# A change to a kernel

A Trainium2 kernel in Tile for eight cores. Each change is traced through the code before it is run; then its result is given, and at the end why.

## The inputs

From the reference program:

~~~python
D_MODEL = 1024
BATCH = 1
SEQ = 512
DEPTH = 2
GRID_W = 64
CTX_LEN = 256
Q_BLOCK = 128
ROPE_THETA = 10000.0
EPS = 1e-6
N_MOD = 6
N_BRANCH = 3
CONV_DIM = 512
CONV_WIDTH = 31
MLA_HEADS = 8
MLA_Q_RANK = 384
MLA_KV_RANK = 256
MLA_NOPE = 64
MLA_ROPE = 32
MLA_V = 64
MLA_QK = MLA_NOPE + MLA_ROPE
GQA_HEADS = 8
GQA_KV_HEADS = 2
GQA_HEAD_DIM = 64
GQA_GROUP = GQA_HEADS // GQA_KV_HEADS
D_FF = 2816
FFN_CONV_WIDTH = 3
MLA_SCALE = MLA_QK ** -0.5
GQA_SCALE = GQA_HEAD_DIM ** -0.5
SECTION_WIDTHS = (2 * CONV_DIM, MLA_Q_RANK, MLA_KV_RANK, MLA_ROPE,
                  GQA_HEADS * GQA_HEAD_DIM, GQA_KV_HEADS * GQA_HEAD_DIM, GQA_KV_HEADS * GQA_HEAD_DIM,
                  N_BRANCH * D_MODEL)
IN_COLS = 2 * CONV_DIM + MLA_Q_RANK + MLA_KV_RANK + MLA_ROPE + (GQA_HEADS + 2 * GQA_KV_HEADS) * GQA_HEAD_DIM + N_BRANCH * D_MODEL
kernel_name = 'hybrid_conv_mla_gqa_dit_trunk'
~~~

The reference program's inputs, by name, type and shape, before any split over the cores:

~~~text
x: bfloat16 [1, 512, 1024]
c: bfloat16 [1, 1024]
ctx: bfloat16 [1, 256, 1024]
c_ctx: bfloat16 [1024]
w_mod: bfloat16 [2, 1024, 6144]
b_mod: bfloat16 [2, 6144]
g_norm1: bfloat16 [2, 1024]
g_norm2: bfloat16 [2, 1024]
w_in: bfloat16 [2, 1024, 5536]
b_gate: bfloat16 [2, 3072]
conv_dw_w: bfloat16 [2, 31, 512]
conv_dw_b: bfloat16 [2, 512]
conv_ln_g: bfloat16 [2, 512]
conv_ln_b: bfloat16 [2, 512]
w_conv_out: bfloat16 [2, 512, 1024]
g_q_a: bfloat16 [2, 384]
w_q_b: bfloat16 [2, 384, 768]
g_kv_a: bfloat16 [2, 256]
w_kv_b: bfloat16 [2, 256, 1024]
g_mla_q: bfloat16 [2, 96]
g_mla_k: bfloat16 [2, 96]
w_mla_o: bfloat16 [2, 512, 1024]
g_gqa_q: bfloat16 [2, 64]
g_gqa_k: bfloat16 [2, 64]
w_gqa_o: bfloat16 [2, 512, 1024]
w_out: bfloat16 [2, 1024, 1024]
w_up: bfloat16 [2, 1024, 5632]
ffn_dw_w: bfloat16 [2, 3, 5632]
ffn_dw_b: bfloat16 [2, 5632]
w_down: bfloat16 [2, 2816, 1024]
~~~

## The kernel

This version passes the check below. Parts that the changes do not touch are left out, as marked.

~~~python
import ml_dtypes
import numpy as np
import concourse.bass as bass
from concourse import mybir
AF = mybir.ActivationFunctionType
ALU = mybir.AluOpType
AX = mybir.AxisListType
BF = mybir.dt.bfloat16
F32 = mybir.dt.float32
F16 = mybir.dt.float16
FR = mybir.dt.float32r
EIGHT = ("core_a", "core_b", "hbm")
EPS = 1e-6
FB = (128, 128, 96)
# ... lines 15 to 31 left out
def build_consts():
# ... lines 33 to 35 left out
    sel[64:128, 1] = 1.0
    rows = np.repeat(np.arange(8), 64).astype(np.float32)
    cols = np.tile(np.arange(64), 8).astype(np.float32)
    own = np.zeros((8, 96, 192), np.float32)
    own[:, :32, 0:32] = 1.0
    own[:, :32, 64:128] = 1.0
# ... lines 42 to 55 stand in the diff
        K(tc, ins, outs, es).run()
class K:
    def __init__(self, tc, ins, outs, es):
        self.tc, self.nc, self.ins, self.outs = tc, tc.nc, ins, outs
        self.const = es.enter_context(tc.sbuf_pool(name="const", bufs=1))
        self.wp = es.enter_context(tc.sbuf_pool(name="wts", bufs=1))
        self.ex = es.enter_context(tc.sbuf_pool(name="exch", bufs=1))
        self.wk = es.enter_context(tc.sbuf_pool(name="work", bufs=1))
        self.wk2 = es.enter_context(tc.sbuf_pool(name="work2", bufs=2))
# ... lines 65 to 72 stand in the diff
        self.view = {}
    def big(self, dtype=F32):
        return self.pb.tile([128, 512], F32, name="big", tag="big")
    def small(self, dtype=F32, cols=512):
        return self.pb.tile([128, cols], dtype, name="sml", tag="big")
    def dst(self, name, shape, dtype=F16):
        if name not in self.dsts:
            self.dsts[name] = self.ex.tile(shape, dtype, name=name)
        return self.dsts[name]
    def gather(self, out, in_, pat, rearr=False, sizes=None):
        cc = self.cc
        sem = cc.sems[self.nsem]
        self.nsem += 1
        kw = {"rearrange": pat, "sizes": sizes} if rearr else {"repeat": pat}
        inc = cc.remote_dma_broadcast_einops(out, in_, remote_sem=sem, **kw)
        cc.wait_inc(sem, inc, acquire=[out])
    def rsq(self, out, ssq, scale, n, P=128):
        nc = self.nc
        v = self.wk2.tile([128, 32], F32, name="rsqv")
        nc.vector.tensor_scalar(v[0:P, 0:n], ssq, scale, EPS, ALU.mult, ALU.add)
        nc.gpsimd.tensor_tensor(out, v[0:P, 0:n], self.nhalf[0:P, 0:n], ALU.pow)
    def setup(self):
        nc, ins, const = self.nc, self.ins, self.const
# ... lines 96 to 100 left out
        self.ident = self.c1[:, 0:128]
# ... lines 102 to 104 left out
        self.identh = const.tile([128, 128], F16, name="identh")
# ... lines 106 to 110 left out
        self.nhalf = const.tile([128, 32], F32, name="nhalf")
# ... lines 112 to 114 left out
        self.ones = const.tile([128, 1], BF, name="ones")
# ... lines 116 to 122 left out
        xin = self.wk.tile([128, 6, 128], BF, name="xin")
# ... lines 124 to 129 left out
        pt = self.small(BF, 1024)
# ... lines 131 to 133 left out
        th = const.tile([128, 16], F32, name="thc")
        nc.scalar.activation(th[:], self.p1[:, 0:16], AF.Tanh, scale=0.5)
        sc = const.tile([128, 16], F32, name="scf")
        nc.vector.scalar_tensor_tensor(sc[:], th[:], 1.0, self.p1[:, 0:16], ALU.add, ALU.mult)
        self.sc = const.tile([128, 8, 2, 2], BF, name="sc")
        scv = sc[:].rearrange("p (s k) -> p k s", s=2)
# ... lines 140 to 153 stand in the diff
    def load_wmod(self, l, between=lambda: None):
        nc, ins = self.nc, self.ins
        w = self.wp.tile([128, 8, 768], BF, name="w_mod", tag="modup")
        if l:
            self.hold(w)
        src = ins["w_mod"][l].rearrange("(k p) c -> p k c", p=128)
        for k in range(0, 8, 2):
            nc.sync.dma_start(out=w[:, k:k + 2, :], in_=src[:, k:k + 2, :])
            between()
        self.wmod[l] = w
# ... lines 164 to 168 left out
    def param_loads(self):
        nc, ins, const, pid = self.nc, self.ins, self.const, self.pid
# ... lines 171 to 176 left out
        self.own = const.tile([96, 192], F32, name="own")
        yield
        ld(out=self.own[:], in_=self.do[bass.ds(pid, 1), :, :].rearrange("a p c -> (a p) c"))
        for nm, c0, w in (("g_mla_q", 0, 96), ("g_mla_k", 96, 96), ("g_gqa_q", 192, 64), ("g_gqa_k", 256, 64)):
# ... lines 181 to 186 left out
        for i, nm in enumerate(("conv_dw_b", "conv_ln_g", "conv_ln_b")):
# ... lines 188 to 194 left out
        nc, const = self.nc, self.const
        pt = self.small(BF, 1024)
# ... lines 197 to 204 left out
        on = const.tile([1, 96], BF, name="onerow")
# ... lines 206 to 211 left out
        nc, const = self.nc, self.const
        for br, P in (("m", 97), ("g", 65)):
# ... lines 214 to 217 left out
        for S in (self.C, self.X):
# ... lines 219 to 221 left out
    def P(self, l, nm, i=0, half=False, P=128):
        c = {"bg": 3 * l + i, "dwb": 6 + l, "lng": 8 + l, "lnb": 10 + l, "qa": 12 + 3 * l + i, "kva": 18 + 2 * l + i,
             "fw": 22 + i + 6 * l, "fb": 58 + i + 2 * l}[nm]
        t = self.p2h if half else self.p2
        return t[0:P, c:c + 1]
    def mods(self, l):
        nc = self.nc
        w = self.wmod[l]
        ps = self.small()
        for k in range(8):
            for b in range(6):
                nc.tensor.matmul(ps[:, 4 * b:4 * b + 4], w[:, k, 128 * b:128 * b + 128], self.sc[:, k].rearrange("p a s -> p (a s)"), start=(k == 0 and b == 0), stop=(k == 7 and b == 5))
        pay = self.wk.tile([128, 6, 2], F32, name="modpay")
        bm = self.p1[:, 16 + 6 * l:22 + 6 * l]
        pv = ps[:, 0:24].rearrange("p (b a s) -> p b a s", a=2, s=2)
        nc.vector.tensor_tensor(pay[:], pv[:, :, 0, :], bm.unsqueeze(2).to_broadcast([128, 6, 2]), ALU.add)
        nc.vector.tensor_tensor(pay[:], pv[:, :, 1, :], pay[:], ALU.add)
        allm = self.dst(f"modall{l}", [128, 8, 12], F32)
        self.gather(allm[:], pay[:].rearrange("p b s -> p (b s)"), "R p f -> S p R f")
        if not hasattr(self, "vpid"):
            self.vpid = nc.vector.partition_id()
        m = self.const.tile([128, 6, 2], F32, name=f"mod{l}")
        view = allm[:].rearrange("p r f -> p (r f)").rearrange("p (j r s) -> p j r s", r=8, s=2)
        nc.vector.tensor_copy(m[:].unsqueeze(2), view[:, :, bass.ds(self.vpid, 1), :])
        A = self.const.tile([128, 2, 2], F32, name=f"modA{l}")
        for i, (j, g) in enumerate(((1, 28), (4, 30))):
            nc.vector.tensor_scalar(A[:, i, :], m[:, j, :], 1.0, self.p1[:, g + l:g + l + 1], ALU.add, ALU.mult)
        g1h = self.const.tile([128, 2], F32, name=f"g1h{l}")
        nc.vector.tensor_scalar(g1h[:], m[:, 2, :], 0.5, None, ALU.mult)
        self.mod[l] = m, A, g1h
# ... lines 252 to 259 left out
        nc, ins = self.nc, self.ins
# ... lines 261 to 273 left out
        glu = self.wtile("w_glu", [128, 8, 128], hold)
# ... lines 275 to 277 left out
        nc, ins, pid = self.nc, self.ins, self.pid
        g = self.wtile("w_gate", [128, 8, 384])
# ... lines 280 to 284 left out
        wo = self.wtile("w_o", [128, 8, 128])
        nc.sync.dma_start(out=wo[0:64], in_=ins["w_mla_o"][l].rearrange("(k p) c -> p k c", p=64))
        nc.sync.dma_start(out=wo[64:128], in_=ins["w_gqa_o"][l].rearrange("(k p) c -> p k c", p=64))
        wout = self.wtile("w_out", [128, 8, 128])
        nc.sync.dma_start(out=wout[:], in_=ins["w_out"][l].rearrange("(k p) c -> p k c", p=128))
    def weights_d(self, l):
        nc, ins, pid = self.nc, self.ins, self.pid
        up = self.wtile("w_up", [128, 8, 2, 352], True, "modup")
        src = ins["w_up"][l].rearrange("(k p) c -> p k c", p=128)
        for k in range(0, 8, 4):
            for h in range(2):
                nc.sync.dma_start(out=up[:, k:k + 4, h, :], in_=src[:, k:k + 4, bass.ds(pid * 352 + 2816 * h, 352)])
        dn = self.wtile("w_dn", [128, 3, 1024])
        for i in range(3):
            nc.sync.dma_start(out=dn[0:FB[i], i, :], in_=ins["w_down"][l, 128 * i:128 * i + FB[i], :])
    def diags(self, l):
        diag = self.W["diag"] = self.wp.tile([128, 16, 64], BF, name="diag")
        for q in range(2):
            self.nc.vector.tensor_tensor(
# ... lines 304 to 353 stand in the diff
        for nm, g0, nope, rot, c0 in (("mq", 0, 64, 32, 0), ("mk", 96, 64, 32, 0), ("gq", 192, 0, 64, 64), ("gk", 256, 0, 64, 64)):
            d = nope + rot
            g = self.gb[:, l, g0:g0 + d]
            C = self.wk.tile([96, d], F32, name="tc" + nm)
            if nope:
                nc.gpsimd.tensor_copy(C[:, 0:nope], g[:, 0:nope])
            nc.gpsimd.tensor_tensor(C[:, nope:d], g[:, nope:d], self.own[:, c0:c0 + rot], ALU.mult)
            Sn = self.wk.tile([96, rot], F32, name="ts" + nm)
            sv = Sn[:].rearrange("p (a h f) -> p a h f", a=2, h=2)
            ov = self.own[:, c0 + rot:c0 + 2 * rot].rearrange("p (a h f) -> p a h f", a=2, h=2)
# ... lines 364 to 367 left out
    def rope(self, out, src, nm, nh, nope, tab=None):
        nc = self.nc
        C, Sn = tab or self.tab[nm]
        d = C.shape[1]
        rot = d - nope
# ... lines 373 to 376 left out
        sv = Sn[:].rearrange("p (a h f) -> p a h f", a=2, h=2)
# ... lines 378 to 381 left out
    def qkv(self, l):
        nc, W = self.nc, self.W
        ht = self.dsts["ht"]
        w = W["w_lat"]
        T = 96
# ... lines 387 to 393 left out
        rs = self.wk.tile([T, 32], F32, name="rs")
        ep = self.wk.tile([T, 32], F32, name="ep")
        new = lambda nm, dt=F32, w=512: self.wkf.tile([T, w], dt, name=nm, tag="wf")
# ... lines 397 to 399 left out
        def bc(ap, h, d):
# ... lines 401 to 405 left out
        sq = new("sqk")
# ... lines 407 to 409 left out
        sq = new("sqa")
# ... lines 411 to 415 left out
        kr = self.wk.tile([T, 32], F32, name="krt")
        Ck, Sk = self.tab["mk"]
        self.rope(kr[:].unsqueeze(1), pkva[0:T, 256:288].unsqueeze(1), None, 1, 0, (Ck[:, 64:96], Sk))
        pgk = sec(1184, 256)
        vp = self.wk.tile([T, 8, 64], F16, name="vpay", tag="vpay", bufs=2)
        nc.scalar.copy(vp[:].rearrange("p (a g) c -> p a g c", a=2), pgk[0:T, 128:256].rearrange("p (a c) -> p a c", a=2).unsqueeze(2).to_broadcast([T, 2, 4, 64]))
# ... lines 422 to 428 stand in the diff
        sq = new("sqg")
        nc.scalar.activation(sq[:, 0:512], pgq[0:T, 0:512], AF.Square, scale=0.125)
        pt = self.big()
        for j in range(5):
            nc.tensor.transpose(pt[:, T * j:T * j + T], la[:, 128 * j:128 * j + 128], self.identf[0:T, 0:T])
        l32 = self.wk.tile([128, 5, T], F32, name="l32")
        lh = self.wk.tile([128, 2, 5, T], F16, name="lath")
        for c0, a, e in ((12 + 3 * l, 0, 3), (18 + 2 * l, 3, 5)):
# ... lines 437 to 463 left out
        sqs = []
        for b in range(2):
            s_ = heads(new("sqmk")[:, 0:256], 64)
            nc.scalar.activation(s_, pk[b][:, :, 0:64], AF.Square, scale=96 ** -0.5)
            sqs.append((12 + 4 * b, s_))
        vp = self.wk.tile([T, 8, 64], F16, name="vpay", tag="vpay", bufs=2)
        for b in range(2):
            nc.scalar.copy(vp[:, 4 * b:4 * b + 4, :], pk[b][:, :, 64:128])
        self.gather(self.dsts["vm"][:, :, 0:64], vp[:], "R (b p) S c -> S (R p) b c", True, dict(p=16))
# ... lines 473 to 479 stand in the diff
        nc.scalar.copy(gp[:, :, 1, :].rearrange("p (a g) c -> p a g c", a=2), ps[0:64, 0:2 * T].rearrange("p (a c) -> p a c", a=2).unsqueeze(2).to_broadcast([64, 2, 4, T]))
        for b in range(2):
            ps = self.big()
            for h in range(4):
                tr(trq, 4 * b + h, 64, ps, h)
            nc.scalar.copy(gp[:, 4 * b:4 * b + 4, 0, :], ps[0:64, 0:4 * T].rearrange("p (h c) -> p h c", h=4))
# ... lines 486 to 504 left out
        for b in range(2):
            o = heads(new("trmk", FR)[:, 0:384], 96)
            r = rs[:, 12 + 4 * b:16 + 4 * b]
            nc.vector.tensor_tensor(o[:, :, 0:64], tk[b], bc(r, 4, 64), ALU.mult)
            nc.vector.tensor_tensor(o[:, :, 64:96], kr[:].unsqueeze(1).to_broadcast([T, 4, 32]), bc(r, 4, 32), ALU.mult)
            trm2.append(o)
        for b in range(2):
            o = heads(new("trmq", FR)[:, 0:384], 96)
# ... lines 513 to 519 stand in the diff
                for h in range(4):
                    tr(src[b], h, 96, ps, h)
                dst, sv = mp[:, 4 * b:4 * b + 4, i, :], ps[0:96, 0:4 * T].rearrange("p (h c) -> p h c", h=4)
                if b:
                    nc.vector.tensor_copy(dst, sv)
                else:
                    nc.scalar.copy(dst, sv)
# ... lines 527 to 580 stand in the diff
        nc.vector.scalar_tensor_tensor(y[0:64, 15:15 + n], th[:, 0:n], 1.0, ps[0:64, 0:n], ALU.add, ALU.mult)
        nc.vector.tensor_copy(y[64:128, 14:14 + n], y[0:64, 15:15 + n])
    def conv_taps(self, l, S):
        nc, W = self.nc, self.W
        n, nh = S.n, S.nh
        y = self.y2[S.name]
# ... lines 587 to 590 left out
        yb = self.wk.tile([128, nh], F16, name="yb" + S.name)
        sq = self.wk2.tile([128, 256], BF, name="ysq")
        nc.scalar.activation(yb[:], pc[:, 0:nh], AF.Identity, bias=self.P(l, "dwb"))
        nc.scalar.activation(sq[:, 0:nh], pc[:, 0:nh], AF.Square, bias=self.P(l, "dwb"))
        st = self.small()
# ... lines 596 to 600 left out
        pay = self.wk.tile([128, 2 * S.nb], F32, name="lnpay" + S.name)
        nc.vector.tensor_copy(pay[:], st[:, 0:2 * S.nb])
        sa = self.dst("ln" + S.name, [128, 8, 2 * S.nb], F32)
        self.gather(sa[:], pay[:], "R p f -> S p R f")
        return yb
    def conv_b(self, l, S, yb):
        nc = self.nc
        n, nh, nb = S.n, S.nh, S.nb
        hb = nh // 128
# ... lines 610 to 627 stand in the diff
                for b in range(hb):
                    c = i * nb + 2 * b + hf
                    nc.tensor.matmul(bc[64 * hf:64 * hf + 64, i * nh + 128 * b:i * nh + 128 * b + 128], rb[:, c:c + 1].to_broadcast([128, 64]), self.identh, start=True, stop=True)
        t = self.wkf.tile([128, 512], F32, name="lnt", tag="wf")
        nc.vector.tensor_tensor(t[:, 0:nh], yb[:], bc[:, 0:nh], ALU.mult)
# ... lines 633 to 635 left out
        th = self.wkf.tile([128, 512], F32, name="lnth", tag="wf")
        nc.scalar.activation(th[:, 0:nh], v[:, 0:nh], AF.Tanh)
        ypay = self.wk.tile([128, nh], F16, name="ypay" + S.name)
        nc.vector.scalar_tensor_tensor(ypay[:], th[:, 0:nh], 1.0, v[:, 0:nh], ALU.add, ALU.mult)
        ya = self.dst("y" + S.name, [128, 8, nh])
# ... lines 641 to 652 stand in the diff
        n, nh = S.n, S.nh
        ya = self.dsts["y" + S.name]
        pc = [self.big(), self.big()]
        for k in range(8):
            for hf in range(2):
                sl = slice(64 * hf, 64 * hf + 64)
                nc.tensor.matmul(pc[hf][:, 0:nh], W["w_co"][sl, k, :], ya[sl, k, :], start=(k == 0), stop=(k == 7))
        u = self.wk.tile([128, n], F16, name="mu0" + S.name)
        for hf in range(2):
            nc.vector.scalar_tensor_tensor(u[:, nh * hf:nh * hf + nh], T[:, 0, nh * hf:nh * hf + nh], 1.0, pc[hf][:, 0:nh], ALU.add, ALU.mult)
# ... lines 663 to 861 stand in the diff
~~~

## The check

Each version is built for the chip and then run in the instruction-level simulator with its race detector on. The run must end, and the outputs must be finite and agree with the reference within bounds. A version can fail by a data race, a semaphore race, a deadlock, NaN or inf, wrong values, a read of memory that it has not written, or a refusal by the build. The simulator fills memory that was never written with NaN and refuses most reads of bytes that still belong to an earlier tile. Tile gives a tile its slot at its first write; tiles of one tag take their slots in the order in which the code first writes them, while other ready work may be reordered; a deadlock over slots is found when the kernel is built.

## Change 1, to the kernel above

~~~diff
--- before.py
+++ after.py
@@ -42,14 +42,19 @@
     for rot, c0 in ((32, 0), (64, 64)):
         c, s = (a.T for a in rope_tables(rot, rows, cols))
         s = s.reshape(512, 2, 2, rot // 4) * np.array([-1.0, 1.0], np.float32)[None, None, :, None]
-        own[:, 32:, c0:c0 + rot] = c.reshape(8, 64, rot)
-        own[:, 32:, c0 + rot:c0 + 2 * rot] = s.reshape(8, 64, rot)
+        for h in range(2):
+            own[:, 32 + 32 * h:64 + 32 * h, c0:c0 + rot] = c.reshape(2, 8, 32, rot)[h]
+            own[:, 32 + 32 * h:64 + 32 * h, c0 + rot:c0 + 2 * rot] = s.reshape(2, 8, 32, rot)[h]
     return (np.concatenate([eye, sel], 1).astype(ml_dtypes.bfloat16), eye, own)
 class Stream:
-    def __init__(self, name, n, nt, cond):
-        self.name, self.n, self.nt, self.cond = name, n, nt, cond
-        self.nb = n // 128
-        self.nh = n // 2
+    def __init__(self, i):
+        self.i, self.name = i, "cab"[i]
+        self.cond = 1 if i == 0 else 0
+        self.sl = slice(256 * i, 256 * i + 256)
+class Wide:
+    def __init__(self, name, a, e):
+        self.name, self.n, self.sl = name, e - a, slice(a, e)
+        self.nb, self.nh = self.n // 128, self.n // 2
 def kernel(tc, ins, outs):
     from contextlib import ExitStack
     with ExitStack() as es:
@@ -65,8 +70,8 @@
         self.wkb = es.enter_context(tc.sbuf_pool(name="workb", bufs=14))
         self.wkf = es.enter_context(tc.sbuf_pool(name="workf", bufs=8))
         self.pb = es.enter_context(tc.psum_pool(name="pbig", bufs=8))
-        self.C = Stream("c", 256, 32, 1)
-        self.X = Stream("x", 512, 64, 0)
+        self.S = [Stream(i) for i in range(3)]
+        self.C, self.X = Wide("c", 0, 256), Wide("x", 256, 768)
         self.es = es
         self.nsem = 0
         self.dsts = {}
@@ -140,14 +145,13 @@
         nc.vector.tensor_scalar(scv, scv, 0.5, None, ALU.mult)
         nc.vector.tensor_copy(self.sc[:, :, 0, :], scv)
         nc.vector.tensor_tensor(self.sc[:, :, 1, :], scv, self.sc[:, :, 0, :], ALU.subtract)
-        self.xT = {}
-        for S, b0 in ((self.C, 0), (self.X, 2)):
-            px = self.small(BF, 1024)
-            for b in range(S.nb):
-                nc.tensor.transpose(px[:, b * 128:b * 128 + 128], xin[:, b0 + b, :], self.ident)
-            xt = const.tile([128, S.n], F32, name="xT" + S.name)
-            nc.vector.tensor_copy(xt[:], px[:, 0:S.n])
-            self.xT[S.name] = xt
+        self.xT = const.tile([128, 768], F32, name="xT")
+        px = self.small(BF, 1024)
+        for b in range(6):
+            nc.tensor.transpose(px[:, b * 128:b * 128 + 128], xin[:, b, :], self.ident)
+        nc.vector.tensor_copy(self.xT[:], px[:, 0:768])
+        self.negid = const.tile([128, 128], BF, name="negid")
+        nc.gpsimd.tensor_scalar(self.negid[:], self.ident, -1.0, None, ALU.mult)
     def some_params(self, k):
         for _ in range(k):
             next(self.plg, None)
@@ -304,50 +308,79 @@
                 diag[64 * q:64 * q + 64],
                 self.ident[64 * q:64 * q + 64, 64 * q:64 * q + 64].unsqueeze(1).to_broadcast([64, 16, 64]),
                 self.p2h[64 * q:64 * q + 64, 80 + 16 * l:96 + 16 * l].unsqueeze(2).to_broadcast([64, 16, 64]), ALU.mult)
-    def norm_stats(self, S):
-        nc = self.nc
-        xt = self.xT[S.name]
+    def rstd(self, out, ssq, scale, n):
+        g = self.nc.gpsimd
+        v = self.wk2.tile([128, 2, 8], F32, name="rsv")
+        g.tensor_scalar(v[:, 0, 0:n], ssq, scale, EPS, ALU.mult, ALU.add)
+        g.tensor_tensor(v[:, 1, 0:n], v[:, 0, 0:n], self.nhalf[:, 0:n], ALU.pow)
+        g.tensor_copy(out[:, 0, 0:n], v[:, 1, 0:n])
+        g.tensor_tensor(out[:, 1, 0:n], v[:, 1, 0:n], out[:, 0, 0:n], ALU.subtract)
+    def square(self, sl, eng):
         sq = self.wkb.tile([128, 512], BF, name="sq", tag="wb")
-        nc.scalar.activation(sq[:, 0:S.n], xt[:], AF.Square)
+        n = sl.stop - sl.start
+        xs = self.xT[:, sl]
+        if eng == "act":
+            self.nc.scalar.activation(sq[:, 0:n], xs, AF.Square)
+        else:
+            self.nc.vector.tensor_tensor(sq[:, 0:n], xs, xs, ALU.mult)
+        return sq
+    def stats(self, name, sqs):
+        nc = self.nc
+        nb = sum(b for _, b in sqs)
         ps = self.small()
-        for b in range(S.nb):
-            nc.tensor.matmul(ps[:, b:b + 1], sq[:, 128 * b:128 * b + 128], self.ones[:], start=True, stop=True)
-        pay = self.wk.tile([128, S.nb], F32, name="stpay" + S.name)
-        nc.vector.tensor_copy(pay[:], ps[:, 0:S.nb])
-        st = self.dst("st" + S.name, [128, 8, S.nb], F32)
-        self.gather(st[:], pay[:], "R p f -> S p R f")
-    def bcast(self, ps, rb, n, P=128, M=128):
-        for b in range(n):
-            self.nc.tensor.matmul(ps[0:M, 128 * b:128 * b + 128], rb[:, b:b + 1].to_broadcast([128, M]), self.ident, start=True, stop=True)
-    def norm_apply(self, l, S, which):
-        nc = self.nc
-        xt = self.xT[S.name]
-        st = self.dsts["st" + S.name]
-        ssq = self.wk2.tile([128, 4], F32, name="ssq")
-        nc.vector.tensor_reduce(ssq[:, 0:S.nb], st[:].rearrange("p r b -> p b r"), AX.X, ALU.add)
-        r = self.wk2.tile([128, 4], F32, name="rbf")
-        self.rsq(r[:, 0:S.nb], ssq[:, 0:S.nb], 1.0 / 1024, S.nb)
-        rb = self.wk2.tile([128, 2, 4], BF, name="rbn")
-        nc.vector.tensor_copy(rb[:, 0, 0:S.nb], r[:, 0:S.nb])
-        nc.vector.tensor_tensor(rb[:, 1, 0:S.nb], r[:, 0:S.nb], rb[:, 0, 0:S.nb], ALU.subtract)
-        bc = self.big()
-        for b in range(S.nb):
-            for i in range(2):
-                nc.tensor.matmul(bc[:, 128 * b:128 * b + 128], rb[:, i, b:b + 1].to_broadcast([128, 128]), self.ident, start=(i == 0), stop=(i == 1))
+        c = 0
+        for sq, k in sqs:
+            for b in range(k):
+                nc.tensor.matmul(ps[:, c:c + 1], sq[:, 128 * b:128 * b + 128], self.ones[:], start=True, stop=True)
+                c += 1
+        pay = self.wk2.tile([128, 8], F32, name="stpay")
+        nc.vector.tensor_copy(pay[:, 0:nb], ps[:, 0:nb])
+        self.gather(self.dsts[name][:], pay[:, 0:nb], "R p f -> S p R f")
+    def norm_bc(self, name, nb):
+        nc = self.nc
+        ssq = self.wk2.tile([128, 8], F32, name="ssq")
+        nc.vector.tensor_reduce(ssq[:, 0:nb], self.dsts[name][:].rearrange("p r b -> p b r"), AX.X, ALU.add)
+        rb = self.wk2.tile([128, 2, 8], BF, name="rbn")
+        self.rstd(rb, ssq[:, 0:nb], 1.0 / 1024, nb)
+        bcs = []
+        for b0 in range(0, nb, 4):
+            bc = self.big()
+            for b in range(b0, min(nb, b0 + 4)):
+                for i in range(2):
+                    nc.tensor.matmul(bc[:, 128 * (b - b0):128 * (b - b0) + 128], rb[:, i, b:b + 1].to_broadcast([128, 128]), self.ident, start=(i == 0), stop=(i == 1))
+            bcs.append(bc)
+        return bcs
+    def norm1(self, l):
+        nc = self.nc
+        bcs = self.norm_bc("st", 6)
+        m, A, _ = self.mod[l]
+        for W, bc, parts in ((self.C, 0, ((0, 0),)), (self.X, 1, ((0, 1), (256, 2)))):
+            cond = 1 if W is self.C else 0
+            n = W.n
+            t = self.wkf.tile([128, 512], F32, name="nt", tag="wf")
+            for a in range(W.sl.start, W.sl.stop, 256):
+                o = a - W.sl.start
+                bp = bcs[a // 512][:, a % 512:a % 512 + 256]
+                nc.vector.scalar_tensor_tensor(t[:, o:o + 256], self.xT[:, a:a + 256], A[:, 0, cond:cond + 1], bp, ALU.mult, ALU.mult)
+            bias = m[:, 0, cond:cond + 1]
+            for o, i in parts:
+                hv = self.hpay[:, :, :, 32 * i:32 * i + 32]
+                tv = t[:, o:o + 256].rearrange("p (s c) -> p s c", s=8)
+                nc.scalar.activation(hv[:, :, 0, :], tv, AF.Identity, bias=bias)
+                nc.vector.scalar_tensor_tensor(hv[:, :, 1, :], tv, bias, hv[:, :, 0, :], ALU.add, ALU.subtract)
+        self.gather(self.dsts["ht"][:], self.hpay[:], "R p S i c -> S p R i c", True)
+        e1 = self.dsts["e1"]
+        for i in range(l, 3):
+            self.gather(e1[:, :, 256 * i:256 * i + 256], self.hpay[:, :, 0, 32 * i:32 * i + 32], "R p a c -> S p R (a c)")
+    def norm2(self, l, S):
+        nc = self.nc
+        (bc,) = self.norm_bc("st" + S.name, 2)
         t = self.wkf.tile([128, 512], F32, name="nt", tag="wf")
         m, A, _ = self.mod[l]
-        nc.vector.scalar_tensor_tensor(t[:, 0:S.n], xt[:], A[:, which, S.cond:S.cond + 1], bc[:, 0:S.n], ALU.mult, ALU.mult)
-        bias = m[:, 3 * which, S.cond:S.cond + 1]
-        if which:
-            h = self.wk.tile([128, S.n], F16, name="hown" + S.name)
-            nc.scalar.activation(h[:], t[:, 0:S.n], AF.Identity, bias=bias)
-            return h[:]
-        o = 0 if S.cond else 32
-        hv = self.hpay[:, :, :, o:o + S.nt]
-        tv = t[:, 0:S.n].rearrange("p (s c) -> p s c", s=8)
-        nc.scalar.activation(hv[:, :, 0, :], tv, AF.Identity, bias=bias)
-        nc.vector.scalar_tensor_tensor(hv[:, :, 1, :], tv, bias, hv[:, :, 0, :], ALU.add, ALU.subtract)
-        return hv[:, :, 0, :]
+        nc.vector.scalar_tensor_tensor(t[:, 0:256], self.xT[:, S.sl], A[:, 1, S.cond:S.cond + 1], bc[:, 0:256], ALU.mult, ALU.mult)
+        h = self.wk.tile([128, 256], F16, name="hown" + S.name)
+        nc.scalar.activation(h[:], t[:, 0:256], AF.Identity, bias=m[:, 3, S.cond:S.cond + 1])
+        self.gather(self.dsts["e2"][:, :, S.sl], h[:], "R p c -> S p R c")
     def rope_gains(self, l):
         nc = self.nc
         self.tab = {}
@@ -422,7 +455,7 @@
         sq = new("sqg")
         nc.scalar.activation(sq[:, 0:128], pgk[0:T, 0:128], AF.Square, scale=0.125)
         nc.vector.tensor_reduce(ms[:, 28:30], heads(sq[:, 0:128], 64), AX.X, ALU.add)
-        self.gather(self.dsts["vg"][:, :, 64:128], vp[:], "R (b p) S c -> S (R p) b c", True, dict(p=16))
+        self.gather(self.dsts["vg"][:, :, 0:64], vp[:], "R (b p) S c -> S (R p) b c", True, dict(p=16))
         tk = self.wk.tile([T, 2, 64], F32, name="tgk")
         self.rope(tk[:], heads(pgk[0:T, 0:128], 64), "gk", 2, 0)
         pgq = sec(672, 512)
@@ -473,7 +506,7 @@
         for c, s_ in sqs:
             nc.vector.tensor_reduce(ms[:, c:c + 4], s_, AX.X, ALU.add)
         yield "up"
-        gp = self.wk.tile([64, 8, 2, T], FR, name="gpay", tag="rsc")
+        gp = self.wk.tile([64, 8, 2, T], FR, name="gpay", tag="xp", bufs=2)
         ps = self.big()
         for h in range(2):
             tr(trk, h, 64, ps, h)
@@ -513,7 +546,7 @@
             nc.vector.tensor_tensor(o, tm[b], bc(rs[:, 4 + 4 * b:8 + 4 * b], 4, 96), ALU.mult)
             trm.append(o)
         yield "mla"
-        mp = self.wk.tile([96, 8, 2, T], FR, name="mlapay", tag="rsx")
+        mp = self.wk.tile([96, 8, 2, T], FR, name="mlapay", tag="xp", bufs=2)
         for i, src in ((1, trm2), (0, trm)):
             for b in range(2):
                 ps = self.big()
@@ -527,54 +560,72 @@
         self.gather(self.dsts["qkm"][0:96], mp[:], "R d S s (b p) -> S d s (b R p)", True, dict(p=16))
     def att_max(self, S, br):
         nc = self.nc
-        n, nb = S.n, S.nb
         P = 96 if br == "m" else 64
         qk = self.dsts["qk" + br]
-        q0 = 0 if S.cond else 256
-        mx = self.wk2.tile([128, 4, 2], F32, name="mx")
+        q0 = S.sl.start
         parts = ((0, 256),) if S.cond else ((0, 384), (384, 768))
-        for b in range(nb):
+        mx = self.wk2.tile([128, 2, 2], F32, name="mx")
+        nm = self.wk2.tile([128, 2], BF, name="nm", bufs=4)
+        for b in range(2):
             for j, (a, e) in enumerate(parts):
                 ps = self.big()
                 nc.tensor.matmul(ps[:, 0:e - a], qk[0:P, 0, q0 + 128 * b:q0 + 128 * b + 128], qk[0:P, 1, a:e], start=True, stop=True)
-                nc.vector.reduce_max(mx[:, b, j:j + 1], ps[:, 0:e - a], axis=AX.X)
-        nm = self.wk2.tile([128, 4], BF, name="nm")
-        if len(parts) == 2:
-            nc.vector.tensor_tensor(mx[:, 0:nb, 0], mx[:, 0:nb, 0], mx[:, 0:nb, 1], ALU.max)
-        nc.vector.tensor_scalar(nm[:, 0:nb], mx[:, 0:nb, 0], -1.0, None, ALU.mult)
+                nc.vector.reduce_max(nm[:, b:b + 1] if S.cond else mx[:, b, j:j + 1], ps[:, 0:e - a], axis=AX.X)
+        if not S.cond:
+            nc.vector.tensor_reduce(nm[:], mx[:], AX.X, ALU.max)
+        return nm
+    def att_row(self, S, br, nm):
+        nc = self.nc
+        P = 96 if br == "m" else 64
         pm = self.small()
-        for b in range(nb):
-            nc.tensor.matmul(pm[P:P + 1, 128 * b:128 * b + 128], nm[:, b:b + 1], self.ident, start=True, stop=True, tile_position=(0, P))
-        nc.scalar.copy(qk[P:P + 1, 0, q0:q0 + n], pm[P:P + 1, 0:n])
-    def att_main(self, S, br, opay):
-        nc = self.nc
-        n = S.n
+        for b in range(2):
+            nc.tensor.matmul(pm[P:P + 1, 128 * b:128 * b + 128], nm[:, b:b + 1], self.negid[:], start=True, stop=True, tile_position=(0, P))
+        nc.scalar.copy(self.dsts["qk" + br][P:P + 1, 0, S.sl], pm[P:P + 1, 0:256])
+    def att_main(self, S, br):
+        nc = self.nc
         scale = 96 ** -0.5 if br == "m" else 64 ** -0.5
         qk, va = self.dsts["qk" + br], self.dsts["v" + br]
-        q0, nk = (0, 256) if S.cond else (256, 768)
-        q = qk[:, 0, q0:q0 + n]
+        nch = 2 if S.cond else 6
         po = self.big()
-        nch = nk // 128
+        pts = []
+        def pv(b):
+            for q in range(2):
+                nc.tensor.matmul(po[:, 65 * q:65 * q + 65], pts[b][:, 128 * q:128 * q + 128], va[:, b, 0:65], start=(b == 0 and q == 0), stop=(b == nch - 1 and q == 1))
         for b in range(nch):
             ps = self.big()
-            nc.tensor.matmul(ps[:, 0:n], qk[:, 1, 128 * b:128 * b + 128], q, start=True, stop=True)
+            nc.tensor.matmul(ps[:, 0:256], qk[:, 1, 128 * b:128 * b + 128], qk[:, 0, S.sl], start=True, stop=True)
             p = self.wkb.tile([128, 512], BF, name="p", tag="wb")
-            nc.scalar.activation(p[:, 0:n], ps[:, 0:n], AF.Exp, scale=scale)
-            nc.tensor.matmul(po[:, 0:n], va[:, b, :], p[:, 0:n], start=(b == 0), stop=(b == nch - 1))
-        o0, s0 = (0, 64) if br == "m" else (64, 0)
-        rc = self.wkf.tile([128, 512], F32, name="rc", tag="wf")
-        nc.vector.reciprocal(rc[o0:o0 + 64, 0:n], po[s0:s0 + 64, 0:n])
-        perm = lambda ap: ap.rearrange("p (b r t) -> p b r t", r=8, t=16)
-        nc.vector.tensor_tensor(opay[o0:o0 + 64, :].rearrange("p (r b t) -> p b r t", r=8, t=16),
-                                perm(po[o0:o0 + 64, 0:n]), perm(rc[o0:o0 + 64, 0:n]), ALU.mult)
+            nc.scalar.activation(p[:, 0:256], ps[:, 0:256], AF.Exp, scale=scale)
+            pts.append(p)
+            if b >= 2:
+                pv(b - 2)
+        for b in range(max(0, nch - 2), nch):
+            pv(b)
+        return po
+    def att_norm(self, po):
+        nc = self.nc
+        ov = po[:, 0:130].rearrange("p (q d) -> p q d", d=65)
+        rc = self.wk2.tile([128, 2, 1], F32, name="rc")
+        nc.vector.reciprocal(rc[:], ov[:, :, 64:65])
+        o = self.wk2.tile([128, 2, 64], F16, name="onorm", bufs=3)
+        nc.vector.tensor_tensor(o[:], ov[:, :, 0:64], rc[:].to_broadcast([128, 2, 64]), ALU.mult)
+        return o
+    def att_out(self, S, br, o, opay):
+        nc = self.nc
+        o0 = 0 if br == "m" else 64
+        pt = self.small(F16, 1024)
+        for q in range(2):
+            nc.tensor.transpose(pt[o0:o0 + 64, 128 * q:128 * q + 128], o[:, q, :], self.identh[:])
+        nc.scalar.copy(opay[o0:o0 + 64, :].rearrange("p (r b t) -> p b r t", r=8, t=16),
+                       pt[o0:o0 + 64, 0:256].rearrange("p (b r t) -> p b r t", r=8, t=16))
     def proj(self, ps, w, c0, M, h, n):
         for k in range(8):
             self.nc.tensor.matmul(ps[0:M, 0:n], w[:, k, c0:c0 + M], h[:, k, :], start=(k == 0), stop=(k == 7))
-    def conv_glu(self, l, S, h):
+    def conv_glu(self, l, S):
         nc, W = self.nc, self.W
         n, nh = S.n, S.nh
         ps = self.big()
-        self.proj(ps, W["w_glu"], 0, 128, h, n)
+        self.proj(ps, W["w_glu"], 0, 128, self.dsts["e1"][:, :, S.sl], n)
         th = self.wkb.tile([64, 512], F16, name="gth", tag="wb")
         nc.scalar.activation(th[:, 0:n], ps[64:128, 0:n], AF.Tanh, scale=0.5)
         y = self.y2[S.name]
@@ -610,18 +661,18 @@
         sa = self.dsts["ln" + S.name]
         s = self.wk2.tile([128, 8], F32, name="lns")
         nc.vector.tensor_reduce(s[:, 0:2 * nb], sa[:].rearrange("p r b -> p b r"), AX.X, ALU.add)
-        mu = self.wk2.tile([128, 4], F32, name="lnmu")
-        nc.vector.tensor_scalar(mu[:, 0:nb], s[:, 0:nb], -1.0 / 512, None, ALU.mult)
-        mq = self.wk2.tile([128, 4], F32, name="lnmq")
-        nc.vector.tensor_tensor(mq[:, 0:nb], mu[:, 0:nb], mu[:, 0:nb], ALU.mult)
-        va = self.wk2.tile([128, 4], F32, name="lnva")
-        nc.vector.scalar_tensor_tensor(va[:, 0:nb], s[:, nb:2 * nb], 1.0 / 512, mq[:, 0:nb], ALU.mult, ALU.subtract)
-        nc.vector.tensor_scalar(va[:, 0:nb], va[:, 0:nb], 0.0, None, ALU.max)
-        r = self.wk2.tile([128, 4], F32, name="lnr")
-        self.rsq(r[:, 0:nb], va[:, 0:nb], 1.0, nb)
+        g = nc.gpsimd
+        v = self.wk2.tile([128, 4, 4], F32, name="lnv4")
+        mu, mq, va, r = (v[:, k, 0:nb] for k in range(4))
+        g.tensor_scalar(mu, s[:, 0:nb], -1.0 / 512, None, ALU.mult)
+        g.tensor_tensor(mq, mu, mu, ALU.mult)
+        g.tensor_scalar(va, s[:, nb:2 * nb], 1.0 / 512, None, ALU.mult)
+        g.tensor_tensor(va, va, mq, ALU.subtract)
+        g.tensor_scalar(va, va, 0.0, EPS, ALU.max, ALU.add)
+        g.tensor_tensor(r, va, self.nhalf[:, 0:nb], ALU.pow)
         rb = self.wk2.tile([128, 8], F16, name="lnrb")
-        nc.vector.tensor_copy(rb[:, 0:nb], r[:, 0:nb])
-        nc.vector.tensor_tensor(rb[:, nb:2 * nb], r[:, 0:nb], mu[:, 0:nb], ALU.mult)
+        g.tensor_copy(rb[:, 0:nb], r)
+        g.tensor_tensor(rb[:, nb:2 * nb], r, mu, ALU.mult)
         bc = self.big()
         for i in range(2):
             for hf in range(2):
@@ -641,12 +692,12 @@
         self.gather(ya[:], ypay[:], "R p c -> S p R c")
     def gate_tile(self, S):
         return self.wk.tile([128, 3, S.n], F16, name="gate" + S.name, tag="gate" + S.name)
-    def gates(self, l, S, h, T, blocks=(0, 1, 2)):
+    def gates(self, l, S, T, blocks=(0, 1, 2)):
         nc = self.nc
         n = S.n
         for b in blocks:
             ps = self.big()
-            self.proj(ps, self.W["w_gate"], 128 * b, 128, h, n)
+            self.proj(ps, self.W["w_gate"], 128 * b, 128, self.dsts["e1"][:, :, S.sl], n)
             nc.scalar.activation(T[:, b, :], ps[:, 0:n], AF.Tanh, scale=0.5, bias=self.P(l, "bg", b, True))
     def merge_a(self, l, S, T):
         nc, W = self.nc, self.W
@@ -663,199 +714,216 @@
         return u
     def merge(self, l, S, T, u0):
         nc, W = self.nc, self.W
-        n = S.n
-        oa = self.view["o" + S.name]
-        u = [u0] + [self.wkb.tile([128, 512], F16, name=f"mu{i}", tag="wb") for i in range(2)]
+        oa = self.dsts["e2"]
+        u = [self.wkb.tile([128, 512], F16, name=f"mu{i}", tag="wb") for i in range(2)]
         po = [self.big(), self.big()]
         for k in range(8):
             for i in range(2):
                 sl = slice(64 * i, 64 * i + 64)
-                nc.tensor.matmul(po[i][:, 0:n], W["w_o"][sl, k, :], oa[sl, k, :], start=(k == 0), stop=(k == 7))
+                nc.tensor.matmul(po[i][:, 0:256], W["w_o"][sl, k, :], oa[sl, k, S.sl], start=(k == 0), stop=(k == 7))
         for i in range(2):
-            nc.vector.scalar_tensor_tensor(u[1 + i][:, 0:n], T[:, 1 + i, :], 1.0, po[i][:, 0:n], ALU.add, ALU.mult)
-        nc.vector.tensor_tensor(u[1][:, 0:n], u[1][:, 0:n], u[2][:, 0:n], ALU.add)
-        mp = self.wk.tile([128, n], F16, name="mpay" + S.name)
-        nc.vector.tensor_tensor(mp[:], u[0][:, 0:n], u[1][:, 0:n], ALU.add)
-        self.gather(self.view["m" + S.name], mp[:], "R p c -> S p R c")
+            nc.vector.scalar_tensor_tensor(u[i][:, 0:256], T[:, 1 + i, :], 1.0, po[i][:, 0:256], ALU.add, ALU.mult)
+        nc.vector.tensor_tensor(u[0][:, 0:256], u[0][:, 0:256], u0, ALU.add)
+        mp = self.wk2.tile([128, 256], F16, name="mpay")
+        nc.vector.tensor_tensor(mp[:], u[0][:, 0:256], u[1][:, 0:256], ALU.add)
+        self.gather(self.dsts["e1"][:, :, S.sl], mp[:], "R p c -> S p R c")
     def outproj(self, l, S):
         nc = self.nc
-        n = S.n
         ps = self.big()
-        self.proj(ps, self.W["w_out"], 0, 128, self.view["m" + S.name], n)
-        xt = self.xT[S.name]
-        nc.vector.scalar_tensor_tensor(xt[:], ps[:, 0:n], self.mod[l][2][:, S.cond:S.cond + 1], xt[:], ALU.mult, ALU.add)
-    def ffn(self, l, S, h):
-        nc, W = self.nc, self.W
-        n = S.n
-        up, dn = W["w_up"], W["w_dn"]
-        F = self.wk.tile([128, 3, n], F16, name="F" + S.name, tag="gate" + S.name)
+        self.proj(ps, self.W["w_out"], 0, 128, self.dsts["e1"][:, :, S.sl], 256)
+        xt = self.xT[:, S.sl]
+        nc.vector.scalar_tensor_tensor(xt, ps[:, 0:256], self.mod[l][2][:, S.cond:S.cond + 1], xt, ALU.mult, ALU.add)
+    def ffn_up(self, l, S):
+        nc, up = self.nc, self.W["w_up"]
+        h = self.dsts["e2"]
+        a, e = {0: (0, 256), 1: (256, 513), 2: (511, 768)}[S.i]
+        n, o = e - a, S.sl.start - a
+        F = self.wk2.tile([128, 3, 256], F16, name="F")
         for i, M in enumerate(FB):
             cs = []
-            for hf in range(2):
+            for hf in (1, 0):
                 half = hf == 1
                 ps = self.big()
                 for k in range(8):
-                    nc.tensor.matmul(ps[0:M, 0:n], up[:, k, hf, 128 * i:128 * i + M], h[:, k, :], start=(k == 0), stop=(k == 7))
+                    nc.tensor.matmul(ps[0:M, 0:n], up[:, k, hf, 128 * i:128 * i + M], h[:, k, a:e], start=(k == 0), stop=(k == 7))
                 w = [self.P(l, "fw", 12 * i + 2 * t + hf, half, M) for t in range(3)]
                 c = self.wkf.tile([128, 512], F32, name=f"cv{hf}", tag="wf")
-                nc.scalar.activation(c[0:M, 0:n], ps[0:M, 0:n], AF.Identity, scale=w[1], bias=self.P(l, "fb", 4 * i + hf, half, M))
-                nc.vector.scalar_tensor_tensor(c[0:M, 1:n], ps[0:M, 0:n - 1], w[0], c[0:M, 1:n], ALU.mult, ALU.add)
-                nc.vector.scalar_tensor_tensor(c[0:M, 0:n - 1], ps[0:M, 1:n], w[2], c[0:M, 0:n - 1], ALU.mult, ALU.add)
+                nc.scalar.activation(c[0:M, 0:256], ps[0:M, o:o + 256], AF.Identity, scale=w[1], bias=self.P(l, "fb", 4 * i + hf, half, M))
+                lo = 1 - o
+                nc.vector.scalar_tensor_tensor(c[0:M, lo:256], ps[0:M, lo + o - 1:o + 255], w[0], c[0:M, lo:256], ALU.mult, ALU.add)
+                hi = min(256, n - o - 1)
+                nc.vector.scalar_tensor_tensor(c[0:M, 0:hi], ps[0:M, o + 1:o + 1 + hi], w[2], c[0:M, 0:hi], ALU.mult, ALU.add)
                 cs.append(c)
-            th = self.wkb.tile([128, 512], F16, name="fth", tag="wb")
-            nc.scalar.activation(th[0:M, 0:n], cs[1][0:M, 0:n], AF.Tanh)
-            nc.vector.scalar_tensor_tensor(cs[1][0:M, 0:n], th[0:M, 0:n], 1.0, cs[1][0:M, 0:n], ALU.add, ALU.mult)
-            nc.vector.tensor_tensor(F[0:M, i, :], cs[0][0:M, 0:n], cs[1][0:M, 0:n], ALU.mult)
-        rp = self.wk.tile([128, 8, n], F16, name="rspay" + S.name, tag="rs" + S.name)
-        for j in range(8):
+                if half:
+                    th = self.wkb.tile([128, 512], F16, name="fth", tag="wb")
+                    nc.scalar.activation(th[0:M, 0:256], c[0:M, 0:256], AF.Tanh)
+            nc.vector.scalar_tensor_tensor(cs[0][0:M, 0:256], th[0:M, 0:256], 1.0, cs[0][0:M, 0:256], ALU.add, ALU.mult)
+            nc.vector.tensor_tensor(F[0:M, i, :], cs[0][0:M, 0:256], cs[1][0:M, 0:256], ALU.mult)
+        return F
+    def ffn_down(self, l, S, F):
+        nc, dn = self.nc, self.W["w_dn"]
+        rp = self.wk.tile([128, 8, 256], F16, name="rspay", tag="xp", bufs=2)
+        for j in range(0, 8, 2):
             ps = self.big()
-            for i, M in enumerate(FB):
-                nc.tensor.matmul(ps[:, 0:n], dn[0:M, i, 128 * j:128 * j + 128], F[0:M, i, :], start=(i == 0), stop=(i == 2))
-            if j % 2:
-                nc.vector.tensor_copy(rp[:, j, :], ps[:, 0:n])
+            for jj in range(2):
+                for i, M in enumerate(FB):
+                    nc.tensor.matmul(ps[:, 256 * jj:256 * jj + 256], dn[0:M, i, 128 * (j + jj):128 * (j + jj) + 128], F[0:M, i, :], start=(i == 0), stop=(i == 2))
+            sv = ps[:].rearrange("p (j c) -> p j c", j=2)
+            if j % 4:
+                nc.vector.tensor_copy(rp[:, j:j + 2, :], sv)
             else:
-                nc.scalar.copy(rp[:, j, :], ps[:, 0:n])
-        self.gather(self.view["rs" + S.name], rp[:], "R p S c -> S p R c", True)
+                nc.scalar.copy(rp[:, j:j + 2, :], sv)
+        self.gather(self.dsts["e1"][:, :, S.sl], rp[:], "R p S c -> S p R c", True)
     def ffn_res(self, l, S):
         nc = self.nc
-        n = S.n
-        ra = self.view["rs" + S.name]
+        ra = self.dsts["e1"]
         ps = self.big()
         for k in range(8):
-            nc.tensor.matmul(ps[:, 0:n], self.identh[:], ra[:, k, :], start=(k == 0), stop=(k == 7))
-        xt = self.xT[S.name]
-        nc.vector.scalar_tensor_tensor(xt[:], ps[:, 0:n], self.mod[l][0][:, 5, S.cond:S.cond + 1], xt[:], ALU.mult, ALU.add)
+            nc.tensor.matmul(ps[:, 0:256], self.identh[:], ra[:, k, S.sl], start=(k == 0), stop=(k == 7))
+        xt = self.xT[:, S.sl]
+        nc.vector.scalar_tensor_tensor(xt, ps[:, 0:256], self.mod[l][0][:, 5, S.cond:S.cond + 1], xt, ALU.mult, ALU.add)
     def declare(self):
-        C, X = self.C, self.X
         for l in range(2):
             self.dst(f"modall{l}", [128, 8, 12], F32)
         self.dst("ht", [128, 8, 2, 96])
         self.dst("qkm", [97, 2, 768], FR)
         self.dst("qkg", [65, 2, 768], FR)
-        self.dst("vm", [128, 6, 128])
-        self.dst("vg", [128, 6, 128])
+        self.dst("vm", [128, 6, 66])
+        self.dst("vg", [128, 6, 66])
+        self.dst("e1", [128, 8, 768])
+        self.dst("e2", [128, 8, 768])
+        self.dst("st", [128, 8, 6], F32)
+        for S in self.S:
+            self.dst("st" + S.name, [128, 8, 2], F32)
+        for W in (self.C, self.X):
+            self.dst("ln" + W.name, [128, 8, 2 * W.nb], F32)
+            self.dst("y" + W.name, [128, 8, W.nh])
         self.hpay = self.wk.tile([128, 8, 2, 96], F16, name="hpay")
         self.mod = {}
-        for S in (C, X):
-            self.dst("st" + S.name, [128, 8, S.nb], F32)
-            e1, e2 = (self.dst(f"e{i}" + S.name, [128, 8, S.n]) for i in range(2))
-            self.view["h1" + S.name] = self.view["rs" + S.name] = e1[:]
-            self.view["o" + S.name] = self.view["h2" + S.name] = e2[:]
-            self.view["m" + S.name] = e1[:]
-            self.dst("ln" + S.name, [128, 8, 2 * S.nb], F32)
-            self.dst("y" + S.name, [128, 8, S.nh])
     def run(self):
         tc, nc = self.tc, self.nc
         self.declare()
-        with tc.collective(replica_groups=[list(range(8))], shared_outs=[t[:] for t in self.dsts.values()], sems=47) as cc:
+        with tc.collective(replica_groups=[list(range(8))], shared_outs=[t[:] for t in self.dsts.values()], sems=52) as cc:
             self.cc = cc
             ms = tc.manual_schedule()
             ms.__enter__()
             self.setup()
             for l in range(2):
                 self.layer(l)
-            X = self.X
-            xb = self.wk.tile([128, 512], BF, name="xb")
-            nc.vector.tensor_copy(xb[:], self.xT["x"][:])
-            pt = self.small(BF, 1024)
-            for b in range(4):
-                nc.tensor.transpose(pt[:, 128 * b:128 * b + 128], xb[:, 128 * b:128 * b + 128], self.ident)
-            op = self.wk.tile([128, 4, 128], BF, name="op")
-            nc.vector.tensor_copy(op[:], pt[:, 0:512].rearrange("p (b c) -> p b c", c=128))
-            oa = self.dst("oa", [128, 4, 1024], BF)[:] if False else self.view["o" + X.name].bitcast(BF).rearrange("p r c -> p (r c)").rearrange("p (b c) -> p b c", b=4)
-            self.gather(oa, op[:], "R p b c -> S p b (R c)")
+            flat = self.dsts["e2"].bitcast(BF)[:].rearrange("p r c -> p (r c)") if False else self.dsts["e2"][:].rearrange("p r c -> p (r c)").bitcast(BF)
+            oas = []
+            for S in self.S[1:]:
+                self.ffn_res(1, S)
+                xb = self.wkb.tile([128, 512], BF, name="xb", tag="wb")
+                nc.scalar.copy(xb[:, 0:256], self.xT[:, S.sl])
+                pt = self.small(BF, 1024)
+                for b in range(2):
+                    nc.tensor.transpose(pt[:, 128 * b:128 * b + 128], xb[:, 128 * b:128 * b + 128], self.ident)
+                op = self.wk2.tile([128, 2, 128], BF, name="op")
+                nc.vector.tensor_copy(op[:], pt[:, 0:256].rearrange("p (b c) -> p b c", c=128))
+                oa = flat[:, 2048 * (S.i - 1):2048 * S.i].rearrange("p (b c) -> p b c", b=2)
+                self.gather(oa, op[:], "R p b c -> S p b (R c)")
+                oas.append(oa)
             ms.__exit__(None, None, None)
-        nc.sync.dma_start(out=self.outs[0][0].rearrange("(b p) c -> p b c", p=128), in_=oa)
+        ov = self.outs[0][0].rearrange("(h b p) c -> h p b c", h=2, p=128)
+        for h, oa in enumerate(oas):
+            (nc.sync, nc.scalar)[h].dma_start(out=ov[h], in_=oa)
+    def until(self, gen, mark):
+        for m in gen:
+            if m == mark:
+                break
     def layer(self, l):
         C, X = self.C, self.X
-        SS = [C, X]
-        full = SS if l == 0 else [X]
-        for S in SS:
-            self.norm_stats(S)
+        SS = self.S[l:]
         if l == 0:
+            self.stats("st", [(self.square(slice(0, 512), "act"), 4), (self.square(slice(512, 768), "act"), 2)])
             self.W = {}
             self.mods(0)
             self.weights_a(0, False)
             self.weights_b(0, False)
             self.setup0()
-        H = {S.name: self.norm_apply(l, S, 0) for S in SS}
-        self.gather(self.dsts["ht"][:], self.hpay[:], "R p S i c -> S p R i c", True)
-        for S in full:
-            self.gather(self.view["h1" + S.name], H[S.name], "R p a c -> S p R (a c)")
+        self.norm1(l)
         self.weights_c(l)
         if l == 0:
+            self.load_wmod(1)
             self.setup2()
         self.rope_gains(l)
         self.diags(l)
-        h1 = {S.name: self.view["h1" + S.name] for S in full}
         q = self.qkv(l)
-        T = {S.name: self.gate_tile(S) for S in full}
-        yb = {}
+        T = {W.name: self.gate_tile(W) for W in ((C, X) if l == 0 else (X,))}
+        yb, u = {}, {}
         self.until(q, "lat")
         if l == 0:
-            self.conv_glu(l, C, h1["c"])
+            self.conv_glu(l, C)
             self.until(q, "up")
-            self.conv_glu(l, X, h1["x"])
+            self.conv_glu(l, X)
             yb["c"] = self.conv_taps(l, C)
             self.until(q, "gqa")
             yb["x"] = self.conv_taps(l, X)
             self.until(q, "mla")
-            self.gates(l, X, h1["x"], T["x"])
-            self.gates(l, C, h1["c"], T["c"])
+            self.gates(l, X, T["x"])
+            self.mods(1)
             self.until(q, None)
-            self.load_wmod(1)
         else:
-            self.gates(l, X, h1["x"], T["x"], (0,))
+            self.gates(l, X, T["x"], (0,))
             self.until(q, "up")
-            self.conv_glu(l, X, h1["x"])
+            self.conv_glu(l, X)
             self.until(q, "gqa")
             yb["x"] = self.conv_taps(l, X)
             self.until(q, "mla")
-            self.gates(l, X, h1["x"], T["x"], (1, 2))
+            self.gates(l, X, T["x"], (1, 2))
             self.until(q, None)
-        op = {S.name: self.wk.tile([128, S.n], F16, name="opay" + S.name) for S in full}
-        u = {}
-        self.att_max(X, "g")
+        self.weights_d(l)
+        op = {S.i: self.wk.tile([128, 256], F16, name="opay" + S.name) for S in SS}
+        nm = {}
+        for S in SS:
+            nm[S.i] = self.att_max(S, "g")
         if l == 0:
+            self.gates(l, C, T["c"])
             self.conv_b(l, C, yb["c"])
-            self.att_max(C, "g")
-        self.att_main(X, "g", op["x"])
+        for S in SS:
+            self.att_row(S, "g", nm[S.i])
+        po, on = {}, {}
+        for S in SS:
+            po[S.i] = self.att_main(S, "g")
         self.conv_b(l, X, yb["x"])
+        for S in SS:
+            nm[S.i] = self.att_max(S, "m")
+            on[S.i] = self.att_norm(po[S.i])
+            self.att_out(S, "g", on[S.i], op[S.i])
+        for S in SS:
+            self.att_row(S, "m", nm[S.i])
         if l == 0:
-            self.att_max(C, "m")
-            self.att_main(C, "g", op["c"])
-        self.att_max(X, "m")
-        if l == 0:
-            self.att_main(C, "m", op["c"])
-            self.gather(self.view["oc"], op["c"][:], "R p c -> S p R c")
-            self.mods(1)
             u["c"] = self.merge_a(l, C, T["c"])
-        self.att_main(X, "m", op["x"])
-        self.gather(self.view["ox"], op["x"][:], "R p c -> S p R c")
-        if l == 0:
-            self.merge(l, C, T["c"], u["c"])
+        for S in SS:
+            po[S.i] = self.att_main(S, "m")
+            o = self.att_norm(po[S.i])
+            self.att_out(S, "m", o, op[S.i])
+            self.gather(self.dsts["e2"][:, :, S.sl], op[S.i][:], "R p c -> S p R c")
         u["x"] = self.merge_a(l, X, T["x"])
-        self.weights_d(l)
-        if l == 0:
-            self.outproj(l, C)
-            self.norm_stats(C)
-        self.merge(l, X, T["x"], u["x"])
-        H = {}
-        if l == 0:
-            H["c"] = self.norm_apply(l, C, 1)
-            self.gather(self.view["h2c"], H["c"], "R p c -> S p R c")
-        self.outproj(l, X)
-        self.norm_stats(X)
-        H["x"] = self.norm_apply(l, X, 1)
-        self.gather(self.view["h2x"], H["x"], "R p c -> S p R c")
+        def loc(S):
+            W = C if S.cond else X
+            a = S.sl.start - W.sl.start
+            return T[W.name][:, :, a:a + 256], u[W.name][:, a:a + 256]
+        for S in SS:
+            self.merge(l, S, *loc(S))
+        for S in SS:
+            self.outproj(l, S)
+            self.stats("st" + S.name, [(self.square(S.sl, "act"), 2)])
+        for S in SS:
+            self.norm2(l, S)
         if l == 0:
             self.weights_a(1, True)
             self.weights_b(1, True)
-        for S in full:
-            self.ffn(l, S, self.view["h2" + S.name])
-        for S in full:
-            self.ffn_res(l, S)
-    def until(self, gen, mark):
-        for m in gen:
-            if m == mark:
-                break
+        F = {}
+        for k, S in enumerate(SS):
+            F[S.i] = self.ffn_up(l, S)
+            if k:
+                self.ffn_down(l, SS[k - 1], F[SS[k - 1].i])
+        self.ffn_down(l, SS[-1], F[SS[-1].i])
+        if l == 0:
+            sqs = []
+            for S in SS:
+                self.ffn_res(l, S)
+                sqs.append((self.square(S.sl, "act"), 2))
+            self.stats("st", sqs)
~~~

### Trace

1. Hunks in order.
- `build_consts`: rows 32:96 of `own` split as two halves of 32. `Stream` now has three 256-token streams; `Wide` keeps C and X.
- `setup`: one `xT` [128,768], one transpose bank, new `negid`.
- Norms: `rstd` on GpSimd, `square`, `stats`, `norm_bc`, `norm1`, `norm2`; dsts `st`, `stc/sta/stb`, `ht`, `e1`, `e2`.
- `qkv`: `vg` payload to columns 0:64; `gpay`, `mlapay` to tag `xp`, bufs 2.
- Attention: `att_max/att_row/att_main/att_norm/att_out`; V tiles 66 wide, queries stationary.
- `conv_glu`, `gates`, `conv_b`: e1 reads, GpSimd statistics.
- `merge`, `outproj`, `ffn_up`, `ffn_down`, `ffn_res`: per stream slices of `e1`, `e2`.
- `declare`, `run`, `layer`: sems 52, two output halves, reordered calls.

2. Token order. Is the new row order consistent? `hpay` takes `t` as `(s c)`, s=8, c=32: core s holds tokens 32s..32s+31 of streams 0, 1, 2 in rows 0:32, 32:64, 64:96. `c.reshape(2, 8, 32, rot)[h]` gives x token 256h+32s+c at row 32+32h+c, the same. The q/k gather places row 16b+p of core R at 128b+16R+p, so stream i position 256i+128b+16r+t is token 256i+32r+16b+t. `att_out` writes `(r b t)` from `(b r t)`, which undoes it. V uses partition 16R+p, chunk b: same key order.

3. Norms. `norm_bc("st", 6)` makes banks for blocks 0-3 and 4-5. For a=0, 256, 512, `bcs[a // 512]` reads columns 0, 256, 0, all written. Each block closes its two-matmul group before the next starts, so a later `first_mm` clears bits only, not data. GpSimd touches only SBUF here, with the same partitions from one instruction to the next. `negid` is written from `ident` before `att_row`.

4. `att_main` accumulation. Two groups share one bank: q=0 in columns 0:65, q=1 in 65:130. `start=(b == 0 and q == 0)` only. The Trainium skill (PSUM, Partial Sum Buffer) says a second group on disjoint columns whose bits were cleared overwrites and then accumulates. For b=0, q=1 finds clear bits; b=1..5 adds. With nch=6, `pv(b - 2)` runs 0..3 in the loop and 4, 5 after; with nch=2 the tail runs 0, 1. Every chunk once, the last with stop. Scores go to other tiles, so other banks.

5. Who writes `va[:, b, 64]`? The gathers write 0:64. The former layout had ones in 64:128 for `vm` and 0:64 for `vg`; the initialising lines are not printed (the loop `for br, P in (("m", 97), ("g", 65))` is a candidate, and it carries no column offset). A fill of the whole tile would suit both layouts; a per-branch fill would not. The printed lines do not decide it, so this stays a residual risk.

6. `att_max`, `att_row`. `nm` is bf16, written by max, not by a sum. C writes one column per b; X reduces [128,2,2] to [128,2]. The product with `negid` gives −max in row P, partitions 96 or 64, legal column tiles. Three `nm` are live with four slots; the second m-branch `nm` waits for the first g-branch one, read by an earlier `att_row`.

7. `att_norm`, `att_out`. One PSUM tensor input on VectorE, reciprocal in SBUF. The transpose writes F16 from F16 at 64 partitions from 0 or 64, 128 elements, even and aligned, so each element keeps its address. ScalarE copies to the same partitions of `opay`.

8. PSUM slots. Three g-branch `po` stay live across `conv_b` and `att_max("m")`: 3 of 8, plus one or two working tiles. `att_norm` frees each. `pts` holds at most 6 of 14 `wb` slots per call, and old ones are read by issued matmuls.

9. Remote writes over live data in `e1`. A core sends `mpay` for S after receiving `o` for S from all. Each sender's `o` copy depends on PE transposes issued after `gates` and `conv_glu`; matmuls complete in program order (the Trainium skill, TensorE: Matmul & The Clock Gate). So h1 reads are over. `rspay` follows receipt of h2, which follows each core's `outproj` of that stream. Layer 1's h1 follows `st`, computed after all `ffn_res`.

10. `e2`. h2 for S follows everyone's `stS`, hence `merge(S)`. `ffn_up` for stream 1 reads 256:513 and stream 2 reads 511:768, across slices; all `norm2` gathers precede. The final output half 1 writes flat 0:2048, rows r=0..2, over all columns. Does another core still read h2 for stream 2? The sender needs `rs` of stream 1 from all, and for k=1 `ffn_up(S2)` precedes `ffn_down(S1)` on PE. All e2 reads are finished; this closes it for 2048:4096 too.

11. FFN edges. Stream 1: n=257, o=0, lo=1 reads ps 0:255; hi=256 reads 1:257. Stream 2: o=1, lo=0 reads 0:256; hi=255 reads 2:257. Stream 0: lo=1, hi=255. Centre reads o:o+256. `cs[0]` is now hf 1 and carries the tanh factor; the product is unchanged. `ffn_down` j=0,2,4,6 fills two halves of a bank, group after group.

12. Slots. `F` has two: F2 needs F0, read by an already issued `ffn_down`. `xp` has two: each old payload is read by an issued gather. `modup`: w_mod 1 is read by `mods(1)` before `weights_d`. No later instruction is needed for a release.

13. Semaphores. Layer 0: mods 2, stats 1, ht 1, h1 3, qkv 4 (one, for `qkg`, taken from unprinted lines), ln and y 4, o 3, m 3, st 3, h2 3, rs 3, st 1 = 31. Layer 1: 1+2+4+2+2+2+2+2+2 = 19, output 2. Total 52, indices 0..51, fits. The same count of the former code gives 41 against 47, so that constant had slack, unless unprinted gathers exist.

14. Space. V tiles shrink 1488 B, `xp` takes 12288 against 14336; `F` adds 3072, `negid` 256, `onorm` 768. Growth is small.

15. `conv_b` on GpSimd: mean, square, variance, max with 0 plus EPS, power; all in `lnv4` in SBUF. `Wide` supplies n, nh, nb, name. `loc` slices T and u at 0 or 256 correctly.

16. Weighing. No fault follows from the printed lines. The riskiest new access is the output gather over `e2`, closed by `ffn_up` before the previous `ffn_down`. Residual doubt lies in the ones column of V and the bf16 max output. The forecast is a pass.

Verdict before the run: it passes the check (chance of passing: 75 in 100).

### Result

The version passed the check.

## Why change 1 passed

A near version deadlocked:

~~~text
concourse.bass_interp.DeadlockException: Deadlock detected!
Tile nm_916 (needed by I-929, InstTensorReduce from kernel.py::575) is waiting for a slot of tag 'nm' (without tag= or offset=, a tile's tag is its name) of pool 'work2' (bufs=2); all of that tag's slots are held by nm_893, nm_901.
If the tiles on a line above must be live at the same time, raise bufs= for their tag or give some of them another tag.
Core 0, ins I-961, InstTensorReduce from kernel.py::663 deadlocked waiting for instruction I-929, InstTensorReduce from kernel.py::575 to start in instruction I-961
[cut]
~~~

From that version to this one:

~~~diff
--- before.py
+++ after.py
@@ -566,5 +566,5 @@
         parts = ((0, 256),) if S.cond else ((0, 384), (384, 768))
         mx = self.wk2.tile([128, 2, 2], F32, name="mx")
-        nm = self.wk2.tile([128, 2], BF, name="nm")
+        nm = self.wk2.tile([128, 2], BF, name="nm", bufs=4)
         for b in range(2):
             for j, (a, e) in enumerate(parts):
~~~

The fragile place is layer 0, where `nm[S.i] = self.att_max(S, "g")` runs for three streams before any `att_row` reads a result. All three `nm` tiles must therefore be live at once. `nm = self.wk2.tile([128, 2], BF, name="nm", bufs=4)` gives them three slots and leaves one spare.

The near version used the pool's `bufs=2`. Its message says nm_893 and nm_901 held both slots, while nm_916 was needed by I-929, the `nc.vector.tensor_reduce(nm[:], mx[:], AX.X, ALU.max)` of the third stream. I-961, the statistics reduce in `conv_b`, waited behind I-929. The message is cut there. The rest of the cycle is likely this: `conv_b`'s broadcast matmuls need the chain that starts at I-961. On TensorE they precede the `att_row` matmul, which is the read that would free nm_893.

The deciding rule comes from the message: a tile waits for a slot of its tag, and tiles live at the same time need that many slots. In the m branch, the first `nm` takes the fourth slot and later ones take slots whose readers, the g-branch `att_row` calls, were already issued. Layer 1 has two streams, so two g-branch tiles are live before their rows.

On a chip. No chip run of this version is shown, and a pass in the simulator leaves that open.

The trace in hindsight. The forecast was right. Step 6 decided it: "Three `nm` are live with four slots". It did not walk the `conv_b` work that lies between the third `att_max` and the first `att_row`, and step 16 named the output gather as the riskiest access instead.

Step 10 is false in "rows r=0..2, over all columns": 2048 elements over rows of 768 fill rows 0 and 1 and only columns 0:512 of row 2. Its ordering argument still holds.

The counts of step 13 (31, 19, 2, total 52; formerly 41) and the bytes of step 14 recount correctly. Step 5 rested on left-out initialising lines; the pass settles that doubt for the simulator, along with the bf16 max output. Step 13 also relied on one unprinted gather.

To carry over. When a loop over streams is split so that every producer runs before the first consumer, count the tiles of each tag live at once against its `bufs`, and check which in-order work lies before the read that frees the first.
